# A change to a kernel

A Trainium2 kernel in raw Bass. Each change is traced through the code before it is run; then its result is given, and at the end why.

## The inputs

From the reference program:

~~~python
D_MODEL = 1024
BATCH = 1
SEQ = 512
DEPTH = 1
D_MIX = D_MODEL
ATTN_WIDTH = D_MIX // 2
HEAD_DIM = 64
N_HEADS = ATTN_WIDTH // HEAD_DIM
CONV_WIDTH = D_MIX - ATTN_WIDTH
CONV_GROUPS = CONV_WIDTH // HEAD_DIM
CONV_K = 31
D_IN = 3 * ATTN_WIDTH + N_HEADS + 2 * CONV_WIDTH
D_FF = int(math.ceil((8 * D_MODEL / 3) / 256) * 256)
Q_BLOCK = 128
N_MOD = 6
EPS = 1e-6
DEPTH_2 = 2
N_A_LAYERS = DEPTH_2 // 2
N_B_LAYERS = DEPTH_2 - N_A_LAYERS
M_EXPAND = 2
M_D_INNER = M_EXPAND * D_MODEL
M_HEADDIM = 64
M_HEADS = M_D_INNER // M_HEADDIM
M_GROUPS = 4
M_D_STATE = 128
M_D_CONV = 4
M_CHUNK = 128
M_CONV_DIM = M_D_INNER + 2 * M_GROUPS * M_D_STATE
M_IN_DIM = 2 * M_D_INNER + 2 * M_GROUPS * M_D_STATE + M_HEADS
SB_HEAD_DIM = 64
SB_HEADS = D_MODEL // SB_HEAD_DIM
SB_WIDTH = SB_HEADS * SB_HEAD_DIM
SB_BLOCK = 128
_drawn_inputs = setup_inputs
def setup_inputs(seed=0):
    out = dict(first_inputs(seed))
    for name, value in second_inputs(seed + 1).items():
        if name != "x":
            out[name + "_2"] = value
    return out
def setup_inputs(seed=0):
    import zlib
    import numpy as np
    out = dict(_drawn_inputs(seed))
    spreads = {}
    factors = {'conv_b': 8.0,
     'conv_ln_g': 3.706,
     'conv_ln_b': 8.0,
     'mix_pre_g': 2.847,
     'mix_post_g': 3.576,
     'ffn_pre_g': 2.721,
     'ffn_post_g': 4.053,
     'ada_b': 3.491,
     'ada_b_2': 4.789,
     'norm_g_2': 2.669,
     'm_conv_b_2': 8.0,
     'm_d_2': 11.914,
     'm_norm_g_2': 4.145,
     'kv_ada_b_2': 8.0,
     'kv_norm_g_2': 8.0}
    for name, (base, spread) in spreads.items():
        noise = np.random.default_rng([zlib.crc32(name.encode()), seed]).standard_normal(out[name].shape)
        drawn = base * np.exp(spread * noise) if base else spread * noise
        out[name] = __import__('jax').numpy.asarray(drawn.astype(out[name].dtype))
    for name, factor in factors.items():
        out[name] = (out[name] * factor).astype(out[name].dtype)
    return out
~~~

## The kernel

This version passes the check below. Parts that the changes do not touch are left out, as marked.

~~~python
from contextlib import ExitStack
import numpy as np
import concourse.bass as bass
from concourse import mybir
F32 = mybir.dt.float32
F32R = mybir.dt.float32r
ALU = mybir.AluOpType
ACT = mybir.ActivationFunctionType
AX = mybir.AxisListType
P = 128
S = 512
TB = S // P
D = 1024
KT = D // P
EPS = 1e-6
NEG = -1.0e30
AW = D // 2
HD = 64
H1 = AW // HD
CT = AW // P
CK = 31
DFF = 2816
FT = DFF // P
MI = 2 * D
MT = MI // P
MH = MI // HD
MG = 4
MN = 128
XT = (MI + 2 * MG * MN) // P
MK = 4
H2 = D // HD
SEGS = [("conv", CT), ("q1", AW // 256), ("k1", AW // 256), ("v1", AW // 256), ("wo", KT // 2),
        ("ffn_in", FT), ("ffn_out", FT // 2), ("xbc", XT // 2), ("z", MT // 2), ("m_out", MT // 2),
        ("k2", KT // 2), ("v2", KT // 2), ("q2", KT // 2), ("z2", KT // 2), ("sb_out", KT // 2)]
FIRST = {}
NPAN = 0
for _name, _n in SEGS:
    FIRST[_name] = NPAN
    NPAN += _n
COUNT = dict(SEGS)
MOD = dict(sh1=0, sc1=8, g1=16, sh2=24, sc2=32, g2=40, msh=48, msc=56, mg=64, kvsh=72, kvsc=80, ssh=88,
           ssc=96, sg=104)
NMOD = 112
NADA = NMOD // 2
# ... lines 45 to 50 stand in the diff
                  ("ffn_post", KT), ("conv_w", CT * CK), ("conv_b", CT), ("ln_g", CT), ("ln_b", CT),
                  ("norm2", 2 * KT), ("mconv_w", XT * MK), ("mconv_b", XT), ("m_norm", MT), ("m_d", MT),
                  ("kv_norm", KT), ("final", KT), ("b_f", 1), ("dt_bias", 1), ("a_log", 1)]:
    VEC[_name] = (NVEC, _n)
    NVEC += _n
CST = dict(ident=0, upper=1, neg_after=2, neg_from=3, ones=4)
def at(c, i):
    return c + 2 * i
def pairs(e, n, body):
    if n // 2 >= 2:
        with e.Fori(0, n // 2) as i:
            for u in range(2):
                body(i, u)
    else:
        for i in range(n // 2):
            for u in range(2):
                body(i, u)
    if n % 2:
        body(n // 2, 0)
def build(nc, x_in, panels, ada, vecs, cst, w_f, w_dt, x_kept, ac_rows, out):
    ctx = ExitStack()
    with ctx:
        def sem(name):
            return ctx.enter_context(nc.semaphore(name))
        def sbuf(scope, name, shape, dt=F32):
            return scope.enter_context(nc.sbuf_tensor(name, shape, dt))
# ... lines 77 to 81 left out
        hhi = sbuf(ctx, "hhi", [P, KT, S], F32R)
        hlo = sbuf(ctx, "hlo", [P, KT, S], F32R)
# ... lines 84 to 86 left out
        ada_raw = sbuf(ctx, "ada_raw", [P, 2, KT, 256])
# ... lines 88 to 91 left out
        cs = sbuf(ctx, "cs", [P, 2, KT])
# ... lines 93 to 95 left out
        ps = ctx.enter_context(nc.psum_tensor("ps", [P, 8, S], F32))
        MODB = 4
        ident = consts[:, CST["ident"], :]
        ones = consts[:, CST["ones"], :]
        ident_r = exact[:, CST["ident"], :]
        def v(name, i=None, n=None):
            a, w = VEC[name]
            if i is None:
                return vec[:, a:a + w]
            return vec[:, a + i:a + i + (n or 1)]
# ... lines 106 to 110 left out
        panels_used = sem("panels_used")
        pair_free = [sem("pair_free0"), sem("pair_free1")]
        ada_landed = [sem("ada_landed0"), sem("ada_landed1")]
# ... lines 114 to 116 left out
        acc_ready = sem("acc_ready")
        mod_done = sem("mod_done")
# ... lines 119 to 125 left out
        def load_panel(e, c, i):
            if c + (0 if isinstance(i, int) else 0) >= 2 or not isinstance(i, int):
                e.wait_ge(lo_split, at(c - 1, i))
            e.dma_start(raw[:, c % 2, :, :].rearrange("p t n -> p (t n)"),
                        panels[at(c, i)]).then_inc(w_landed[c % 2], 16)
        def load_ada(e, c, i):
            if c >= ADA_OWN + 2:
                e.wait_ge(acc_ready, at(c - 1, i))
            e.dma_start(ada_raw[:, c % 2, :, :].rearrange("p k n -> p (k n)"),
                        ada[at(c, i)]).then_inc(ada_landed[c % 2], 16)
        def split_hi(e, c, i):
            e.wait_ge(w_landed[c % 2], (c // 2 + i + 1) * 16)
            if c >= 2 or not isinstance(i, int):
                e.wait_ge(panels_used, at(c - 1, i))
            e.activation(whi[:, c % 2, :, :], raw[:, c % 2, :, :], ACT.Copy).then_inc(hi_split, 1)
        def split_lo(e, c, i):
            e.wait_ge(hi_split, at(c + 1, i))
            e.tensor_tensor(wlo[:, c % 2, :, :], raw[:, c % 2, :, :], whi[:, c % 2, :, :].bitcast(F32),
                            ALU.subtract).then_inc(lo_split, 1)
        def ada_reduce(e, c, i, sums=None):
            e.wait_ge(ada_landed[c % 2], (c // 2 + i + 1 - ADA_OWN // 2) * 16)
            which = 0 if c < ADA_C2 else 1
            e.tensor_tensor(ada_raw[:, c % 2, :, :], ada_raw[:, c % 2, :, :],
# ... lines 149 to 155 stand in the diff
                e.tensor_tensor((ada_acc[:, c % 2, :] if sums is None else sums).unsqueeze(1) if width == 1 else part, part,
                                ada_raw[:, c % 2, width:2 * width, :], ALU.add).then_inc(done, 1)
        def ada_columns(e, c, i):
            e.wait_ge(acc_ready, at(c + 1, i))
            for b in range(2):
                col = c * 2 + i * 4 + b
# ... lines 162 to 167 stand in the diff
            e.tensor_tensor(mod[:, lo:hi], ps[:, bank, lo:hi], v("ada_b")[:, lo:hi], ALU.add).then_inc(mod_read, 1)
        PASSES = ((whi, 0), (whi, 1), (wlo, 0))
        def in_panel(e, c, qc, i, src, by_token):
            e.wait_ge(lo_split, at(c + 1, i))
            e.wait_ge(pair_free[qc % 2], qc // 2 + 1 + i)
            for b in range(TB if by_token else 2):
                for k in range(KT):
                    for n, (w, part) in enumerate(PASSES):
                        flags = dict(start=(k == 0 and n == 0), stop=(k == KT - 1 and n == 2))
                        if by_token:
                            o = ps[:, 2 * (qc % 2) + b // 2, (b % 2) * 256:(b % 2) * 256 + 256]
                            mm = e.matmul(o, src[part][:, k, b * P:(b + 1) * P],
                                          w[:, c % 2, 2 * k:2 * k + 2, :], **flags)
                        else:
                            mm = e.matmul(ps[:, 2 * (qc % 2) + b, :], w[:, c % 2, 2 * k + b, :],
                                          src[part][:, k, :], **flags)
            mm.then_inc(panels_used, 1)
        def out_projection(e, name, parts, ready=None):
            c0, n = FIRST[name], COUNT[name]
            per = n // len(parts)
            def panel(c, i, src, k0, first, last):
                e.wait_ge(lo_split, at(c + 1, i))
# ... lines 190 to 197 left out
                mm.then_inc(panels_used, 1)
            for s, src in enumerate(parts):
                lo = 1 if s == 0 else 0
                hi = per - 1 if s == len(parts) - 1 else per
# ... lines 202 to 218 left out
        def stream(e, name, *, load=False, hi=False, lo=False, keep_last=0):
            c0, n = FIRST[name], COUNT[name]
            def step(i, u):
                if load:
                    load_panel(e, c0 + u + 4, i)
                if hi:
                    split_hi(e, c0 + u + 2, i)
                if lo:
                    split_lo(e, c0 + u + 2, i)
            ahead = 4 if load else 2
            whole = min(n, NPAN - ahead - c0)
            if whole == n:
                pairs(e, n - keep_last, step)
            else:
                for k in range(whole):
                    step(k // 2, k % 2)
        def out_block(name, parts):
            with nc.Block() as block:
                @block.sync
                def _(sp):
                    stream(sp, name, load=True, keep_last=1)
                @block.scalar
                def _(act):
                    act.activation(warm[:], ones[:, 0:1], ACT.Sqrt)
                    stream(act, name, hi=True, keep_last=1)
                @block.vector
                def _(dve):
                    stream(dve, name, lo=True, keep_last=1)
                @block.tensor
                def _(pe):
                    out_projection(pe, name, parts)
# ... lines 250 to 252 left out
        warm = sbuf(ctx, "warm", [P, 1])
        ORDER = [7, 6, 0, 1, 2, 3, 4, 5]
        def boundary(post, gate, targets, final=False, mods=None, room=None, panel=None, count=1, split=True,
# ... lines 256 to 263 left out
            with ExitStack() as tmp:
# ... lines 265 to 274 left out
                with nc.Block() as block:
                    if split and panel:
                        @block.sync
                        def _(sp):
                            load_panel(sp, panel[0] + 3, 0)
# ... lines 280 to 301 left out
                    def _(pe):
                        for s in norms:
# ... lines 304 to 310 left out
                            for j in range(KT):
                                pe.wait_ge(*n_("sq_ready", (KT if s and normed else 0) + j + 1))
                                pe.matmul(ps[:, bank, :], ones, sq[:, j % 3, :], start=j == 0,
                                          stop=j == KT - 1).then_inc(N["ss_used"], 1)
                            if late and s == 0:
                                a0, a1, sums = late
                                pe.wait_ge(*n_("std_ready", 1))
                                pe.wait_ge(acc_ready, a1)
# ... lines 319 to 325 stand in the diff
                            c, qc = panel
                            pe.wait_ge(pair_free[qc % 2], qc // 2 + 1)
                            pe.wait_ge(lo_split, c + 1)
# ... lines 329 to 339 left out
                            mm.then_inc(panels_used, 1)
                            for r in range(1, count):
                                in_panel(pe, c + r, qc + r, 0, (thi, tlo), False)
                    @block.vector
                    def _(dve):
                        if mods:
                            read_mod(dve, *mods)
                            dve.wait_ge(mod_read, read_counts[mods])
                        if normed:
                            dve.tensor_tensor(coef[:, 0, :], v(post), m(gate), ALU.mult).then_inc(N["coef_ready"], 1)
                        def target_coefs():
                            for t, (gain, sc, sh, thi, tlo) in enumerate(targets):
                                dve.scalar_tensor_tensor(out=coef[:, 1 + t, :], in0=m(sc), scalar=1.0, in1=gain,
                                                         op0=ALU.add, op1=ALU.mult).then_inc(N["coef_ready"], 1)
# ... lines 354 to 396 left out
                        for t, (gain, sc, sh, thi, tlo) in enumerate(targets):
                            if not t:
                                dve.wait_ge(*n_("coef_ready", normed + nt))
                            def lo(k):
                                n = t * KT + k
                                dve.wait_ge(*n_("hi_ready", n + 1))
                                dve.scalar_tensor_tensor(out=tlo[:, k, :], in0=h0[:, k % 2, :],
                                                         scalar=m(sh)[:, k:k + 1], in1=thi[:, k, :].bitcast(F32),
                                                         op0=ALU.add, op1=ALU.subtract).then_inc(N["lo_ready"], 1)
# ... lines 406 to 415 left out
                    if normed:
                        @block.gpsimd
                        def _(pool):
                            for j in range(0, KT, 2):
                                k = ORDER[j]
                                pool.wait_ge(*n_("scaled", j + 1))
                                pool.tensor_tensor(x[:, k, :], x[:, k, :], y[:, k, :],
                                                   ALU.add).then_inc(N["x_new0"], 1)
                    if final:
                        @block.sync
                        def _(sp):
                            for k in range(KT):
                                sp.wait_ge(*n_("out_ready", k + 1))
                                sp.dma_start(out[k], y[:, k, :]).then_inc(N["out_stored"], 16)
                            sp.wait_ge(N["out_stored"], 16 * KT)
            for name, n in (("y_kept", normed), ("sq_ready", KT * len(norms)), ("ss_used", KT * len(norms)),
                            ("std_ready", len(norms)), ("rs_ready", len(norms)), ("scaled", KT * normed), ("x_new0", KT // 2 * fresh),
# ... lines 433 to 439 stand in the diff
            dve.wait_ge(ws_ready, base + 2)
            dve.tensor_copy(whi_s[:, :, 0:n], raw_s[:, :, 0:n]).then_inc(ws_ready, 1)
            dve.wait_ge(ws_ready, base + 3)
            dve.tensor_tensor(wlo_s[:, :, 0:n], raw_s[:, :, 0:n], whi_s[:, :, 0:n].bitcast(F32),
                              ALU.subtract).then_inc(ws_ready, 1)
        def small_projection(pe, whi_s, wlo_s, ready):
            pe.wait_ge(ws_ready, ready)
            for k in range(KT):
                for n, (w, part) in enumerate(((whi_s, hhi), (whi_s, hlo), (wlo_s, hhi))):
# ... lines 449 to 483 left out
        with ExitStack() as seg:
# ... lines 485 to 519 left out
                def _(act):
                    act.wait_ge(setup, 32)
                    act.activation(cs[:].rearrange("p a b -> p (a b)"), vec[:, 0:2 * KT],
                                   ACT.Silu).then_inc(ada_chain, 1)
                    act.activation(exact[:], consts[:, 0:4, :], ACT.Copy)
                    act.wait_ge(x_landed, 16)
                    for k in range(KT):
                        if k >= 3:
                            act.wait_ge(xss, k - 2)
                        act.activation(xsq[:, k % 3, :], x[:, k, :], ACT.Square).then_inc(xsq_ready, 1)
                    act.wait_ge(xss, KT)
                    act.wait_ge(pair_free[0], 1)
                    act.activation(rs0[:], ps[:, 0, :], ACT.Sqrt, bias=eps[:, 0:1], scale=1.0 / D).then_inc(x_std, 1)
                    split_hi(act, 0, 0)
                    split_hi(act, 1, 0)
                @block.gpsimd
                def _(pool):
                    pool.wait_ge(ada_chain, 1)
                    for c in range(ADA_FIRST):
                        if BY[c] == "P":
                            pool.wait_ge(*landed(c))
                            pool.tensor_tensor(landing(c), landing(c),
                                               cs[:, 0, :].unsqueeze(2).to_broadcast([P, KT, 256]),
                                               ALU.mult).then_inc(first_mul, 1)
# ... lines 544 to 599 left out
            boundary("none", None, [(v("mix_pre"), "sc1", "sh1", hhi, hlo)], mods=(0, ADA_FIRST),
                     panel=(0, 0), split=False, given=rs0[:])
        with ExitStack() as kept:
            macc = sbuf(kept, "macc", [P, 8, 256])
            with ExitStack() as seg:
# ... lines 605 to 615 left out
                sel = sbuf(seg, "sel", [P, H1], F32R)
# ... lines 617 to 622 left out
                ncum = lsq[0:H1, 2, :]
# ... lines 624 to 628 left out
                A = {k: sem("a1_" + k) for k in ("tap", "sel", "lf", "nc_hi", "nc", "qkhi", "hfree",
# ... lines 630 to 633 left out
                a0, w0 = ADA_FIRST, FIRST["wo"]
                DENSE = 7
                scale = HD ** -0.5
                units = [divmod(n, TB) for n in range(NU)]
                PLACE = {4: 4, 5: 6, 6: 8, 7: 5, 8: 7, 9: 9}
# ... lines 639 to 646 stand in the diff
                    j = min(at_hand, key=lambda j: ((j, left[j] - 1) in TAPS[-1:], left[j]))
                    TAPS.append((j, left[j]))
                    left[j] += 1
                TAP_NO = {jt: n for n, jt in enumerate(TAPS)}
                def conv_taps(dve, n0, n1):
                    for n in range(n0, min(n1, len(TAPS))):
                        j, tap = TAPS[n]
                        w = v("conv_w", j * CK + tap)
                        src = u[:, j, tap:tap + S]
                        if tap == 0:
                            dve.tensor_scalar(cv[:, j, :], src, w, v("conv_b", j), ALU.mult,
                                              ALU.add).then_inc(A["tap"], 1)
                        else:
                            dve.wait_ge(A["tap"], TAP_NO[j, tap - 1] + 1)
                            dve.scalar_tensor_tensor(out=cv[:, j, :], in0=src, scalar=w, in1=cv[:, j, :],
                                                     op0=ALU.mult, op1=ALU.add).then_inc(A["tap"], 1)
                with nc.Block() as block:
# ... lines 664 to 673 stand in the diff
                                sp.dma_start(raw[:, j % 2, :, :].rearrange("p t n -> p (t n)"),
# ... lines 675 to 683 stand in the diff
                    def _(pe):
                        for c in range(1, DENSE):
# ... lines 686 to 693 stand in the diff
                            nw = max(nk, 2 * P)
                            if n == 0:
                                pe.wait_ge(pair_free[0], 4)
                                pe.wait_ge(pair_free[1], 4)
                                pe.wait_ge(A["nc"], 2)
                                pe.wait_ge(A["sel"], 3)
# ... lines 700 to 743 left out
                        def project(m):
                            H, r = divmod(m, KT)
                            name, c, b = HALVES[H]
                            if r == 0:
# ... lines 748 to 751 left out
                                else:
                                    pe.wait_ge(pair_free[0], 5)
# ... lines 754 to 765 left out
                            if r == KT - 1:
                                mm.then_inc(A["half"], 1)
                                if b == 1:
                                    pe.sem_inc(panels_used, 1)
# ... lines 770 to 776 left out
                        def mean():
                            pe.wait_ge(A["tap"], len(TAPS))
                            pe.wait_ge(mod_read, read_counts[(10, 12)])
                            for j in range(CT):
                                mm = pe.matmul(ps[:, 4, :], ones, cv[:, j, :], start=j == 0, stop=j == CT - 1)
                            mm.then_inc(A["mean"], 1)
                        def variance():
                            pe.wait_ge(A["centred"], CT)
                            for j in range(CT):
                                pe.wait_ge(A["sq"], j + 1)
                                mm = pe.matmul(ps[:, 4, :], ones, lsq[:, j, :], start=j == 0, stop=j == CT - 1)
# ... lines 788 to 793 stand in the diff
                                for _ in range(half):
                                    project(m)
                                    m += 1
# ... lines 797 to 838 left out
                    def _(act):
                        for s in range(DENSE):
                            pair = s % 2
# ... lines 842 to 912 left out
                        act.activation(lrs[:], ps[:, 4, :], ACT.Sqrt, bias=eps[:, 0:1], scale=1.0 / AW).then_inc(A["std"], 1)
                        split_hi(act, w0 + 2, 0)
                        act.wait_ge(panels_used, 10)
                        for j in range(CT):
                            act.wait_ge(A["scaled"], j + 1)
                            act.activation(lsq[:, j, :], cv[:, j, :], ACT.Silu, bias=v("ln_b", j)).then_inc(A["silu"], 1)
                            act.wait_ge(A["silu"], j + 1)
                            act.activation(hhi[:, CT + j, :], lsq[:, j, :], ACT.Copy).then_inc(A["chi"], 1)
                        act.activation(warm[:], ones[:, 0:1], ACT.Sqrt)
                        for r in range(3, 5):
                            split_hi(act, w0 + r, 0)
                    @block.vector
# ... lines 925 to 935 stand in the diff
                        for s in range(DENSE):
                            pair = s % 2
                            bank = ps[:, 2 * pair:2 * pair + 2, :]
                            if s < 4:
                                dve.wait_ge(sg_ready, s + 1)
                                ins = dve.tensor_tensor(u[:, s, CK - 1:], ps[:, 2 * pair, :], sg[:, pair, :], ALU.mult)
                                ins.then_inc(pair_free[pair], 1)
                                dve.wait_ge(pair_free[pair], s // 2 + 2)
                                if s == 0:
                                    dve.wait_ge(pad_ready, 1)
                            elif s == 4:
                                dve.wait_ge(A["qkhi"], 1)
                                dve.scalar_tensor_tensor(out=qlo[:, 0:2, :], in0=bank, scalar=scale,
                                                         in1=qhi[:, 0:2, :].bitcast(F32), op0=ALU.mult,
                                                         op1=ALU.subtract).then_inc(pair_free[pair], 1)
                            elif s == 5:
                                dve.wait_ge(A["qkhi"], 2)
                                dve.tensor_tensor(klo[:, 0:2, :], bank, khi[:, 0:2, :].bitcast(F32),
                                                  ALU.subtract).then_inc(pair_free[pair], 1)
# ... lines 955 to 957 left out
                            if s == 4:
# ... lines 959 to 968 left out
                                dve.tensor_tensor_scan(ncum, ones[0:H1, 0:1].to_broadcast([H1, S]), nlf, 0.0,
                                                       ALU.mult, ALU.add).then_inc(A["lf"], 1)
# ... lines 971 to 994 left out
                        for n in range(NU + 4):
# ... lines 996 to 1011 left out
                            if n == NU:
                                dve.wait_ge(A["mean"], 1)
                                for j in range(CT):
                                    dve.scalar_tensor_tensor(out=cv[:, j, :], in0=ps[:, 4, :], scalar=-1.0 / AW,
                                                             in1=cv[:, j, :], op0=ALU.mult,
                                                             op1=ALU.add).then_inc(A["centred"], 1)
                        assert done_taps >= len(TAPS)
# ... lines 1019 to 1024 left out
                        split_lo(dve, w0 + 2, 0)
                        for j in range(CT):
                            dve.wait_ge(A["chi"], j + 1)
                            dve.tensor_tensor(hlo[:, CT + j, :], lsq[:, j, :], hhi[:, CT + j, :].bitcast(F32),
                                              ALU.subtract).then_inc(A["clo"], 1)
                        for r in range(3, 5):
                            split_lo(dve, w0 + r, 0)
# ... lines 1032 to 1088 stand in the diff
            assert MH * TB == P
            dtq = sbuf(seg, "dtq", [P, P])
            acq = sbuf(seg, "acq", [P, P])
            state = sbuf(seg, "state", [P, MG, MI // MG])
            dt_seq = sem("dt_seq")
            rows_stored = sem("rows_stored")
# ... lines 1095 to 1101 stand in the diff
                wd_lo = sbuf(tmp, "wd_lo", [P, KT, P], F32R)
                dtt = sbuf(tmp, "dtt", [P, 4, P])
                one_row = sbuf(tmp, "one_row2", [P, P])
# ... lines 1105 to 1107 left out
                xs_ready = sem("xs_ready")
                with nc.Block() as block:
                    @block.sync
# ... lines 1111 to 1127 stand in the diff
                        def step(i, r):
                            pair = (q0 + r) % 2
                            act.wait_ge(panels_used, at(c0 + r + 1, i))
                            for b in range(2):
# ... lines 1132 to 1134 left out
                                act.activation(xbc[:, bass.ds(t, 1), :], ps[:, 2 * pair + b, :], ACT.Identity,
                                               bias=vec[:, bass.ds(bc, 1)],
                                               scale=vec[:, bass.ds(wc, 1)]).then_inc(tap0, 1)
                            split_hi(act, c0 + r + 2, i)
                            act.wait_ge(taps, 6 * r + 6 + i * 12)
                            for half in (1, 0):
                                both = xbc[:, bass.ds(2 * r + i * 4, 2), half * 256:half * 256 + 256]
                                act.activation(both, both, ACT.Silu).then_inc(xs_ready, 1)
                        pairs(act, 4, step)
# ... lines 1144 to 1146 left out
                    def _(dve):
# ... lines 1148 to 1150 left out
                        def step(i, r):
                            pair = (q0 + r) % 2
                            for s in range(1, MK):
                                for b in range(2):
# ... lines 1155 to 1160 left out
                                    ins = dve.scalar_tensor_tensor(
                                        out=xbc[:, bass.ds(t, 1), s:S], in0=ps[:, 2 * pair + b, 0:S - s],
                                        scalar=vec[:, bass.ds(wc, 1)], in1=xbc[:, bass.ds(t, 1), s:S],
                                        op0=ALU.mult, op1=ALU.add)
                                    ins.then_inc(taps, 1)
                            dve.wait_ge(taps, 6 * r + 6 + i * 12)
                            dve.sem_inc(pair_free[pair], 1)
                            split_lo(dve, c0 + r + 2, i)
                        pairs(dve, 4, step)
# ... lines 1170 to 1172 left out
                        dve.tensor_tensor(dtq[:], dtt[:, 2, :], dtt[:, 1, :], ALU.add).then_inc(dt_seq, 1)
                        dve.tensor_scalar(aneg[:, 1:2], aneg[:, 0:1], -1.0, None, ALU.mult).then_inc(dt_seq, 1)
                        dve.wait_ge(dt_seq, 4)
                        dve.tensor_scalar(dtt[:, 3, :], dtq[:], aneg[:, 1:2], None, ALU.mult).then_inc(dt_seq, 1)
                        dve.wait_ge(dt_seq, 5)
# ... lines 1178 to 1194 stand in the diff
            NN = TB * NB
            c0, q0, cm = FIRST["z"], 44, FIRST["m_out"]
            IN_LAYING = [4, 4, 4, 0]
# ... lines 1198 to 1220 left out
            def lo_part(dve, g):
                for t in range(4 * g, 4 * g + 4):
                    hi, lo = hi_lo(t)
                    dve.wait_ge(G["hi"], t + 1)
                    dve.tensor_tensor(lo, xbc[:, t, :], hi.bitcast(F32), ALU.subtract).then_inc(G["lo"], 1)
# ... lines 1226 to 1229 left out
            with ExitStack() as tmp:
# ... lines 1231 to 1251 left out
                with nc.Block() as block:
# ... lines 1253 to 1271 left out
                    def _(pe):
# ... lines 1273 to 1361 left out
                        def m_panel(k):
# ... lines 1363 to 1368 left out
                            for j in range(4):
                                parts = hi_lo(4 * g + j)
# ... lines 1371 to 1384 left out
                    def _(act):
# ... lines 1386 to 1389 left out
                        def take_z(p):
                            pair = (q0 + p) % 2
# ... lines 1392 to 1457 left out
                    def _(pool):
                        for n in range(NN):
                            c, b = n // NB, n % NB
                            pool.wait_ge(M["dec"], n + 1)
                            pool.wait_ge(M["cbm"], c + 1)
                            pool.tensor_tensor(dec[:, n % 2, :, :], dec[:, n % 2, :, :],
                                               cb[:, b // 2, :].unsqueeze(1).to_broadcast([P, HB, P]),
                                               ALU.mult).then_inc(M["mat"], 1)
# ... lines 1466 to 1556 left out
        with ExitStack() as seg:
# ... lines 1558 to 1569 left out
            c0, q0 = FIRST["k2"], 52
# ... lines 1571 to 1590 left out
            with nc.Block() as block:
                @block.sync
                def _(sp):
                    for r in range(2):
                        load_ada(sp, NADA - 2 + r, 0)
                    for j in range(4, 6):
                        sp.wait_ge(lo_split, c0 + j - 1)
                        sp.dma_start(raw[:, (c0 + j) % 2, :, :].rearrange("p t n -> p (t n)"),
                                     panels[place(j)]).then_inc(w_landed[(c0 + j) % 2], 16)
                    sp.dma_start(x_kept, x[:]).then_inc(x_stored, 16)
                    for j in range(6, 20):
                        sp.wait_ge(lo_split, c0 + j - 1)
                        sp.dma_start(raw[:, (c0 + j) % 2, :, :].rearrange("p t n -> p (t n)"),
                                     panels[place(j)]).then_inc(w_landed[(c0 + j) % 2], 16)
                    sp.wait_ge(B["t_done"], NU)
                    sp.wait_ge(B["olo"], KT)
                    sp.dma_start(x[:], x_kept).then_inc(x_back, 16)
                @block.gpsimd
                def _(pool):
                    for r in range(2):
                        ada_reduce(pool, NADA - 2 + r, 0)
                    for n in range(NU):
                        nk = (n % TB + 1) * P
                        pool.wait_ge(B["rest"], n + 1)
                        pool.tensor_tensor(sig[:, n % 3, :, 0:nk], sig[:, n % 3, :, 0:nk],
                                           rest[:, n % 2, :, S - nk + 1:S + 1], ALU.mult).then_inc(B["am"], 1)
                @block.tensor
                def _(pe):
# ... lines 1619 to 1667 left out
                    def project(n, kt):
                        mh, r = divmod(n, STEPS)
                        name, i, b, c = half_of(mh)
                        if r == 0 and kt == 0:
                            if b == 0:
                                pe.wait_ge(lo_split, c + 1)
                            if mh >= 2:
                                before, ib, _, _ = half_of(mh - 2)
# ... lines 1676 to 1749 left out
                def _(act):
                    for j in range(9):
                        pair = (q0 + j) % 2
# ... lines 1753 to 1809 left out
                def _(dve):
                    dve.memset(zero[:], 0.0).then_inc(B["zero"], 1)
                    dve.memset(rest[:, :, :, S:S + 1], 1.0).then_inc(B["zero"], 1)
                    for j in range(9):
                        pair = (q0 + j) % 2
# ... lines 1815 to 1892 left out
def kernel(**inputs):
# ... lines 1894 to 1916 left out
    vectors = dict(
# ... lines 1918 to 1921 left out
        norm2=_tiles(g["norm_g_2"]),
# ... lines 1923 to 1949 left out
~~~

## The check

Each version is built for the chip and then run in the instruction-level simulator with its race detector on. The run must end, and the outputs must be finite and agree with the reference within bounds. A version can fail by a data race, a semaphore race, a deadlock, NaN or inf, wrong values, a read of memory that it has not written, or a refusal by the build. The simulator fills memory that was never written with NaN and refuses most reads of bytes that still belong to an earlier tile.

## Change 1, to the kernel above

~~~diff
--- before.py
+++ after.py
@@ -45,6 +45,7 @@
 ADA_C2 = 24
 ADA_FIRST = 10
 ADA_OWN = 8
+ADA_POOL = 12
 VEC = {}
 NVEC = 0
 for _name, _n in [("c", KT), ("c2", KT), ("ada_b", NMOD), ("mix_pre", KT), ("mix_post", KT), ("ffn_pre", KT),
@@ -149,7 +150,7 @@
                             cs[:, which, :].unsqueeze(2).to_broadcast([P, KT, 256]),
                             ALU.mult).then_inc(ada_mul, 1)
             for width, before, done in ((4, ada_mul, ada_add), (2, ada_add, ada_add2), (1, ada_add2, acc_ready)):
-                e.wait_ge(before, at(c + 1 - ADA_FIRST, i))
+                e.wait_ge(before, at(c + 1 - ADA_POOL, i))
                 if width == 1 and sums is None:
                     e.wait_ge(mod_done, at(c - 1, i))
                 part = ada_raw[:, c % 2, 0:width, :]
@@ -162,6 +163,15 @@
                 mm = e.matmul(ps[:, MODB, col:col + 1] if isinstance(i, int) else ps[:, MODB, bass.ds(col, 1)],
                               ada_acc[:, c % 2, b * P:(b + 1) * P], ones[:, 0:1], start=True, stop=True)
             mm.then_inc(mod_done, 1)
+        def ada_direct(e, c):
+            e.wait_ge(ada_landed[c % 2], (c // 2 + 1 - ADA_OWN // 2) * 16)
+            which = 0 if c < ADA_C2 else 1
+            for b in range(2):
+                for k in range(KT):
+                    mm = e.matmul(ps[:, MODB, 2 * c + b:2 * c + b + 1], ada_raw[:, c % 2, k, b * P:(b + 1) * P],
+                                  cs[:, which, k:k + 1], start=k == 0, stop=k == KT - 1)
+            mm.then_inc(mod_done, 1)
+            e.sem_inc(acc_ready, 1)
         def read_mod(e, a0, a1, bank=MODB):
             e.wait_ge(mod_done, a1)
             lo, hi = 2 * a0, 2 * a1
@@ -319,7 +329,7 @@
                                 for a in range(a0, a1):
                                     for b in range(2):
                                         mm = pe.matmul(ps[:, 7, 2 * a + b:2 * a + b + 1],
-                                                       sums[:, a - a0, b * P:(b + 1) * P], ones[:, 0:1], start=True,
+                                                       sums(a)[:, b * P:(b + 1) * P], ones[:, 0:1], start=True,
                                                        stop=True)
                                     mm.then_inc(mod_done, 1)
                         if panel:
@@ -433,7 +443,7 @@
                             ("x_new1", KT // 2 * fresh), ("h0_ready", KT * nt), ("hi_ready", KT * nt),
                             ("lo_ready", KT * nt), ("coef_ready", nt + normed)):
                 done[name] += n
-        read_counts = {(0, ADA_FIRST): 1, (10, 12): 2, (12, 20): 3, (20, 42): 4, (42, 54): 5, (54, 56): 6}
+        read_counts = {(0, ADA_FIRST): 1, (10, 12): 2, (12, 20): 3, (20, 41): 4, (41, 54): 5, (54, 56): 6}
         def split_small(dve, whi_s, wlo_s, raw_s, n, base):
             for w in (whi_s, wlo_s):
                 dve.memset(w[:].bitcast(F32), 0.0).then_inc(ws_ready, 1)
@@ -639,8 +649,8 @@
                 HALVES = (("q", 7, 0), ("k", 8, 0), ("q", 7, 1), ("k", 8, 1), ("v", 9, 0), ("v", 9, 1))
                 PIECES = [4] * 8 + [5, 5, 6] + [0] * (NU - 11)
                 HALF_AT = {2: 0, 4: 1, 6: 2, 8: 3, 10: 4, 11: 5}
-                DENSE_TAPS = [10, 10, 10, 8, 4, 9, 10]
-                UNIT_TAPS = [4, 5] * 4 + [6] * 3 + [3] * 3 + [0] * 2
+                DENSE_TAPS = [11, 11, 11, 9, 5, 10, 11]
+                UNIT_TAPS = [4, 5] * 4 + [5] * 4 + [0] * 4
                 TAPS, left = [], {j: 0 for j in range(CT)}
                 for n in range(CT * CK):
                     at_hand = [j for j in left if left[j] < CK and n >= sum(DENSE_TAPS[:j])]
@@ -664,10 +674,12 @@
                     @block.sync
                     def _(sp):
                         sp.dma_start(wf_raw[:].rearrange("p k n -> p (k n)"), w_f).then_inc(small_landed, 16)
-                        order = ["w4", "a12", "w5", "a13", "w6", "w7", "w8", "w9", "w10", "w11", "w12", "a14", "w13", "a15",
+                        order = ["w4", "w5", "w6", "w7", "w8", "w9", "w10", "a12", "a13", "w11", "w12", "a14", "w13", "a15",
                                  "a16", "a17", "a18", "w14", "a19", "a20", "w15", "a21", "w16"]
                         for kind, j in ((one[0], int(one[1:])) for one in order):
                             if kind == "a":
+                                if j < 14:
+                                    sp.wait_ge(mod_done, j - 1)
                                 load_ada(sp, j, 0)
                             else:
                                 sp.wait_ge(lo_split, j - 1)
@@ -675,9 +687,12 @@
                                              panels[PLACE.get(j, j)]).then_inc(w_landed[j % 2], 16)
                     @block.gpsimd
                     def _(pool):
-                        for r in range(2):
-                            ada_reduce(pool, a0 + r, 0)
-                        pool.wait_ge(A["tap"], len(TAPS) - 16)
+                        pool.tensor_tensor(sel[:], ident[:, 0:H1], ident[:, 32:32 + H1], ALU.add).then_inc(A["sel"], 1)
+                        for r in (2, 3):
+                            pool.wait_ge(A["sel"], r - 1)
+                            pool.tensor_tensor(sel[:], sel[:].bitcast(F32), ident[:, 32 * r:32 * r + H1],
+                                               ALU.add).then_inc(A["sel"], 1)
+                        pool.wait_ge(A["tap"], len(TAPS))
                         for r in range(2, 10):
                             ada_reduce(pool, a0 + r, 0, macc[:, r - 2, :])
                     @block.tensor
@@ -686,8 +701,6 @@
                             in_panel(pe, c, c, 0, (hhi, hlo), c == 6)
                             if c == 2:
                                 small_projection(pe, wf_hi, wf_lo, 4)
-                            if c in (3, 4):
-                                ada_columns(pe, a0 + c - 3, 0)
                         def logits(n):
                             t, qb = units[n]
                             nk = (qb + 1) * P
@@ -788,6 +801,8 @@
                             mm.then_inc(A["var"], 1)
                         m = 0
                         for n in range(NU + 3):
+                            if n < 2:
+                                ada_direct(pe, a0 + n)
                             if n < NU:
                                 logits(n)
                                 half = (PIECES[n] + 1) // 2
@@ -925,11 +940,6 @@
                     def _(dve):
                         dve.memset(u[:, :, 0:CK - 1], 0.0).then_inc(pad_ready, 1)
                         dve.memset(ncx[:].bitcast(F32), 0.0).then_inc(pad_ready, 1)
-                        dve.tensor_tensor(sel[:], ident[:, 0:H1], ident[:, 32:32 + H1], ALU.add).then_inc(A["sel"], 1)
-                        for r in (2, 3):
-                            dve.wait_ge(A["sel"], r - 1)
-                            dve.tensor_tensor(sel[:], sel[:].bitcast(F32), ident[:, 32 * r:32 * r + H1],
-                                              ALU.add).then_inc(A["sel"], 1)
                         dve.wait_ge(small_landed, 16)
                         split_small(dve, wf_hi, wf_lo, wf_raw, H1, 0)
                         done_taps = 0
@@ -1032,57 +1042,85 @@
                         dve.sem_inc(pair_free[0], 1)
                         dve.sem_inc(pair_free[1], 2)
             boundary("mix_post", "g1", [(v("ffn_pre"), "sc2", "sh2", hhi, hlo)], panel=(FIRST["ffn_in"], 10),
-                     late=(12, 20, macc))
-        with ExitStack() as seg:
-            fhi = sbuf(seg, "fhi", [P, FT, S], F32R)
-            flo = sbuf(seg, "flo", [P, FT, S], F32R)
-            fg = sbuf(seg, "fg", [P, 2, S])
-            g_ready = sem("g_ready")
-            prod_ready = sem("prod_ready")
-            fhi_ready = sem("fhi_ready")
-            flo_ready = sem("flo_ready")
-            c0, q0, a0 = FIRST["ffn_in"], 10, 20
-            parts = [(0, ADA_C2 - a0), (ADA_C2 - a0, FT)]
-            with nc.Block() as block:
-                @block.sync
-                def _(sp):
-                    pairs(sp, FT, lambda i, r: (load_panel(sp, c0 + r + 4, i), load_ada(sp, a0 + r + 2, i)))
-                @block.gpsimd
-                def _(pool):
-                    for lo, hi in parts:
-                        pairs(pool, hi - lo, lambda i, r, lo=lo: ada_reduce(pool, a0 + lo + r, i))
-                @block.scalar
-                def _(act):
-                    def step(i, r):
-                        pair = (q0 + r) % 2
-                        act.wait_ge(panels_used, at(c0 + r + 1, i))
-                        act.activation(fg[:, pair, :], ps[:, 2 * pair, :], ACT.Silu).then_inc(g_ready, 1)
-                        split_hi(act, c0 + r + 2, i)
-                    pairs(act, FT, step)
-                @block.vector
-                def _(dve):
-                    def step(i, r):
-                        pair = (q0 + r) % 2
-                        t = r + i * 2
-                        dve.wait_ge(g_ready, at(r + 1, i))
-                        dve.tensor_tensor(fg[:, pair, :], ps[:, 2 * pair + 1, :], fg[:, pair, :],
-                                          ALU.mult).then_inc(prod_ready, 1)
-                        dve.wait_ge(prod_ready, at(r + 1, i))
-                        dve.tensor_copy(fhi[:, bass.ds(t, 1), :], fg[:, pair, :]).then_inc(fhi_ready, 1)
-                        dve.wait_ge(fhi_ready, at(r + 1, i))
-                        dve.tensor_tensor(flo[:, bass.ds(t, 1), :], fg[:, pair, :],
-                                          fhi[:, bass.ds(t, 1), :].bitcast(F32),
-                                          ALU.subtract).then_inc(pair_free[pair], 1)
-                        split_lo(dve, c0 + r + 2, i)
-                    pairs(dve, FT, step)
-                    read_mod(dve, 20, 42)
-                @block.tensor
-                def _(pe):
-                    pairs(pe, FT - 1, lambda i, r: (in_panel(pe, c0 + 1 + r, q0 + 1 + r, i, (hhi, hlo), False),
-                                                    ada_columns(pe, a0 + r, i)))
-                    ada_columns(pe, a0 + FT - 1, 0)
-            out_block("ffn_out", [(fhi, flo)])
-        boundary("ffn_post", "g2", [(v("norm2", 0, KT), "msc", "msh", hhi, hlo)], panel=(FIRST["xbc"], 32))
+                     late=(12, 20, lambda a: macc[:, a - 12, :]))
+        with ExitStack() as kept:
+            macc2 = sbuf(kept, "macc2", [P, 9, 256])
+            fg = sbuf(kept, "fg", [P, 2, S])
+            def sums(a):
+                if a < 50:
+                    return macc2[:, a - 41, :]
+                return fg[:, (a - 50) // 2, (a % 2) * 256:(a % 2) * 256 + 256]
+            with ExitStack() as seg:
+                fhi = sbuf(seg, "fhi", [P, FT, S], F32R)
+                flo = sbuf(seg, "flo", [P, FT, S], F32R)
+                g_ready = sem("g_ready")
+                prod_ready = sem("prod_ready")
+                fhi_ready = sem("fhi_ready")
+                flo_ready = sem("flo_ready")
+                c0, q0, a0 = FIRST["ffn_in"], 10, 20
+                parts = [(0, ADA_C2 - a0), (ADA_C2 - a0, FT - 1)]
+                with nc.Block() as block:
+                    @block.sync
+                    def _(sp):
+                        pairs(sp, FT - 1, lambda i, r: (load_panel(sp, c0 + r + 4, i), load_ada(sp, a0 + r + 2, i)))
+                        load_panel(sp, c0 + 5, (FT - 2) // 2)
+                    @block.gpsimd
+                    def _(pool):
+                        for lo, hi in parts:
+                            pairs(pool, hi - lo, lambda i, r, lo=lo: ada_reduce(pool, a0 + lo + r, i))
+                    @block.scalar
+                    def _(act):
+                        def step(i, r):
+                            pair = (q0 + r) % 2
+                            act.wait_ge(panels_used, at(c0 + r + 1, i))
+                            act.activation(fg[:, pair, :], ps[:, 2 * pair, :], ACT.Silu).then_inc(g_ready, 1)
+                            split_hi(act, c0 + r + 2, i)
+                        pairs(act, FT, step)
+                    @block.vector
+                    def _(dve):
+                        def step(i, r):
+                            pair = (q0 + r) % 2
+                            t = r + i * 2
+                            dve.wait_ge(g_ready, at(r + 1, i))
+                            dve.tensor_tensor(fg[:, pair, :], ps[:, 2 * pair + 1, :], fg[:, pair, :],
+                                              ALU.mult).then_inc(prod_ready, 1)
+                            dve.wait_ge(prod_ready, at(r + 1, i))
+                            dve.tensor_copy(fhi[:, bass.ds(t, 1), :], fg[:, pair, :]).then_inc(fhi_ready, 1)
+                            dve.wait_ge(fhi_ready, at(r + 1, i))
+                            dve.tensor_tensor(flo[:, bass.ds(t, 1), :], fg[:, pair, :],
+                                              fhi[:, bass.ds(t, 1), :].bitcast(F32),
+                                              ALU.subtract).then_inc(pair_free[pair], 1)
+                            split_lo(dve, c0 + r + 2, i)
+                        pairs(dve, FT, step)
+                        read_mod(dve, 20, 41)
+                    @block.tensor
+                    def _(pe):
+                        pairs(pe, FT - 1, lambda i, r: (in_panel(pe, c0 + 1 + r, q0 + 1 + r, i, (hhi, hlo), False),
+                                                        ada_columns(pe, a0 + r, i)))
+                c0 = FIRST["ffn_out"]
+                with nc.Block() as block:
+                    @block.sync
+                    def _(sp):
+                        for k in range(COUNT["ffn_out"] - 1):
+                            load_panel(sp, c0 + k + 4, 0)
+                            load_ada(sp, 43 + k, 0)
+                        load_ada(sp, 53, 0)
+                    @block.gpsimd
+                    def _(pool):
+                        for a in range(41, 54):
+                            ada_reduce(pool, a, 0, sums(a))
+                    @block.scalar
+                    def _(act):
+                        act.activation(warm[:], ones[:, 0:1], ACT.Sqrt)
+                        stream(act, "ffn_out", hi=True, keep_last=1)
+                    @block.vector
+                    def _(dve):
+                        stream(dve, "ffn_out", lo=True, keep_last=1)
+                    @block.tensor
+                    def _(pe):
+                        out_projection(pe, "ffn_out", [(fhi, flo)])
+            boundary("ffn_post", "g2", [(v("norm2", 0, KT), "msc", "msh", hhi, hlo)], panel=(FIRST["xbc"], 32),
+                     late=(41, 54, sums))
         with ExitStack() as seg:
             xbc, _, y2lo = shared_sbuf(seg, ("xbc", [P, XT, S], F32),
                                        [("y_place", [P, MT, S], F32), ("y2lo", [P, XT - MT, S], F32R)])
@@ -1095,7 +1133,7 @@
             x_stored = sem("x_stored")
             x_back = sem("x_back")
             G = {k: sem("g_" + k) for k in ("z", "gated", "sq", "ss", "std", "rs", "scaled", "hi", "lo")}
-            c0, q0, a0 = FIRST["xbc"], 32, 42
+            c0, q0 = FIRST["xbc"], 32
             with ExitStack() as tmp:
                 wd_raw = sbuf(tmp, "wd_raw", [P, KT, MH])
                 wd_hi = sbuf(tmp, "wd_hi", [P, KT, P], F32R)
@@ -1111,17 +1149,11 @@
                     def _(sp):
                         sp.dma_start(wd_raw[:].rearrange("p k n -> p (k n)"), w_dt).then_inc(small_landed, 16)
                         sp.dma_start(x_kept, x[:]).then_inc(x_stored, 16)
-                        pairs(sp, XT // 2 - 2, lambda i, r: (load_panel(sp, c0 + r + 4, i),
-                                                             load_ada(sp, a0 + r + 2, i)))
-                        for r in range(2):
-                            load_panel(sp, c0 + r + 4, XT // 4 - 1)
+                        pairs(sp, XT // 2, lambda i, r: load_panel(sp, c0 + r + 4, i))
                         sp.wait_ge(dt_seq, 6)
                         for c in range(TB):
                             sp.dma_start(ac_rows[:, c * P:(c + 1) * P],
                                          acq[c * MH:(c + 1) * MH, :]).then_inc(rows_stored, 16)
-                    @block.gpsimd
-                    def _(pool):
-                        pairs(pool, XT // 2, lambda i, r: ada_reduce(pool, a0 + r, i))
                     @block.scalar
                     def _(act):
                         act.activation(aneg[:, 0:1], v("a_log"), ACT.Exp).then_inc(dt_seq, 1)
@@ -1178,17 +1210,14 @@
                         dve.tensor_tensor_scan(acq[:], one_row[:], dtt[:, 3, :], 0.0, ALU.mult,
                                                ALU.add).then_inc(dt_seq, 1)
                         pairs(dve, XT // 2 - 4, lambda i, r: step(i, r + 4))
-                        read_mod(dve, 42, 54)
                     @block.tensor
                     def _(pe):
                         def step(i, r):
                             in_panel(pe, c0 + 1 + r, q0 + 1 + r, i, (hhi, hlo), False)
-                            ada_columns(pe, a0 + r, i)
                         step(0, 0)
                         step(0, 1)
                         small_projection(pe, wd_hi, wd_lo, 8)
                         pairs(pe, XT // 2 - 3, lambda i, r: step(i, 2 + r))
-                        ada_columns(pe, a0 + XT // 2 - 1, 0)
             GH = MH // MG
             HB = 4
             NB = MH // HB
~~~

### Trace

1. Hunks in order.
- `ADA_POOL = 12`; the `ada_reduce` waits now subtract 12.
- New `ada_direct`: PE reads `ada_raw` and `cs`, writes bank 4 columns, raises `mod_done` and `acc_ready`.
- `late` carries a function `sums(a)`.
- `read_counts` keys become (20,41) and (41,54).
- `DENSE_TAPS` and `UNIT_TAPS` are redistributed.
- SP order: a12 and a13 move after w10 and wait on `mod_done`.
- Pool builds `sel` and waits for all taps; chunks 10 and 11 leave Pool, and the PE dense loop loses `ada_columns`. PE runs `ada_direct` at n=0 and n=1. DVE loses the `sel` adds.
- FFN: `macc2` and `fg` go in an outer scope, chunks 20..40 are handled in ffn_in, and 41..53 in a custom ffn_out block feeding a late boundary.
- The xbc segment drops all its ada work.

2. Tap tables. DENSE is 11+11+11+9+5+10+11 = 68. UNIT is 36+20 = 56 over 16 entries, as before. The total is 124 = CT*CK, so `assert done_taps >= len(TAPS)` can hold. Channel j becomes available at n ≥ 0, 11, 22, 33. The first 11 taps are all channel 0, below 31, so `min` never sees an empty list. Each tap after tap 0 of its channel still waits on `TAP_NO[j, tap-1] + 1`.

3. `ada_direct(10)`: it waits for `ada_landed[0] >= (5+1-4)*16 = 32`, the formula `ada_reduce` used. Chunk 8 gives 16 and chunk 10 gives 32. The first `load_ada` in this block is a12, so chunks 10 and 11 were issued earlier, in lines left out. The operands are `ada_raw[:, 0, k, 128 cols]` and `cs[:, 0, k:k+1]`, both F32 in SBUF with 128 partitions; the output is [128,1] in bank 4, columns 20 and 21. Each column is a closed start/stop group of 8 before the next opens, so the bit clearing that a `first_mm` does over its bank (the Trainium skill, PSUM page) destroys no open partial. The sum over k and partitions equals the old multiply, adds and ones-matmul.

4. Is slot 0 overwritten while PE reads it? SP waits `mod_done >= j - 1` = 11 before a12. That increment is attached to the last matmul, and the skill's TensorE page says matmuls complete in program order. So the trailing `e.sem_inc(acc_ready, 1)`, which marks dispatch only, is not what protects the bytes. a13 waits for `mod_done` 12. Both slots close there.

5. Can Pool's increment stand in for PE's on `acc_ready`? The wait of a13 is for 12. Pool could raise 11 to 12 with chunk 12 only after `pool.wait_ge(A["tap"], len(TAPS))`. The DVE reaches tap 124 at unit 11, since 68+36 = 104 taps end with unit 7 and four units of 5 follow. PE's increment for chunk 11 precedes `logits(1)` in PE's stream. The exact DVE wait per unit is left out, but unit 11 consumes PE results far beyond n=1. SP also waits for `mod_done` 12 first. No ambiguity is visible.

6. SP order against deadlock. w10 needs `lo_split` 9, that is, panels 0..8 split; the hi split of 8 needs `panels_used` 7, met by the dense phase. a12 needs PE at n=0 and a13 needs n=1. PE's first two units project m 0..7, all from panel 7, so they need neither w10 nor later ones. a14 waits for `acc_ready` 13, hence for all taps; w13 queues behind it but serves only wo. Nothing up to unit 11 needs w13. No cycle is printed.

7. Where is `read_mod(dve, 10, 12)`? Its line is left out. It now cannot finish before PE reaches n=1. If it stood inside the dense loop it would block the DVE too early; just before or inside the unit loop it is harmless as long as PE's n=0 trip needs no DVE unit work. The printed bank 4 consumer, `mean()`, waits for `mod_read`. This stays a residual risk.

8. `sel` on Pool: SBUF only, elementwise on the same partitions, with semaphore waits 1 and 2 between the steps. `pe.wait_ge(A["sel"], 3)` guards the read. `ident` comes from an earlier segment. The old DVE statements are gone, so the count stays 3.

9. Reduce counts. Chunk 12 waits for `ada_mul >= 1`, the first increment on that semaphore now that 10 and 11 bypass it. Chunk 20 waits for 9. With Fori, c=24 and i=8 give 40, which waits for 29. `acc_ready` is still c+1, because PE supplied 11 and 12. Chunk 20 waits for `mod_done` 19; the late boundary brought 20.

10. ffn_in loops. `pairs(21)` on SP loads ada 22..41 in the Fori, then body(10,0) loads 42 and panel 38; the extra `load_panel(c0 + 5, 10)` is panel 39, as the old last trip was. Pool handles 20..23, then 24..40 (17 items, last i=8). PE columns run over 20..40, the last at columns 80 and 81. `mod_done` is 41, which is what `read_mod(dve, 20, 41)` needs. Load 42 waits for `acc_ready` 41, met by chunk 40.

11. ffn_out. SP loads panels 40..49 and ada 43..52, then 53. Load 43 waits for 42, given by Pool's chunk 41. That reduce waits for `ada_landed[1]` = 17*16, and odd loads 9..41 number 17. With `sums` given, no `mod_done` wait exists, so Pool does not wait on PE directly. `lo_split` 39 for panel 40 comes from the lo stream's first step. Final `acc_ready` is 54. Chunks 41..49 fill `macc2` 0..8; 50..53 fill the four halves of `fg`. Are late `fg` reads of ffn_in in the way? That block has ended, and no one but Pool uses `fg` in this one.

12. Late boundary. PE waits for `acc_ready` 54, writes bank 7 columns 82..107 and raises `mod_done` 13 times, from 41 to 54. The key (41,54) exists with count 5. `g2` (40..47), `msh` and `msc` (48..63) and `mg` (64..71) lie below 82 and are already read. `kvsh` starts at 72, `kvsc` and the stick-breaking columns follow; they are used later. The DVE side of late is left out but already serves (12,20).

13. Space in ffn: hhi/hlo 32768, x 16384, raw/whi/wlo 49152, ada_raw 16384, ada_acc 2048, consts and exact 4608, vec 1932, mod 448, cs 64 make 123788. With fhi/flo 90112 and fg 4096 that is 217996; `macc2` adds 9216, giving 227212 against 229376 in 224 KiB. The passing version already exceeded 212992, so the 16 KiB scratch is not withheld here. At most about 2 KiB remains for the small unseen tensors. It is tight but fits. The sizes of x and some others are inferred from use.

14. xbc: `pairs(sp, 12)` gives panel offsets 4..15, the same as ten plus two. Its removed `read_mod` has its data from step 12. In k2, load 54 waits for 53, load 55 for 54, and the reduces wait for `mod_done` 53 and 54. All are met. `c0` is reassigned only after the first FFN block exits.

15. Weighing: no printed line gives a failure. The riskiest access is the DMA of a12/a13 over `ada_raw` while PE reads it directly, closed by `sp.wait_ge(mod_done, j - 1)`. The unseen place of `read_mod(10, 12)` and the small SBUF margin keep some doubt. The forecast is a pass.

Verdict before the run: it passes the check (chance of passing: 80 in 100).

### Result

The version passed the check.

## Why change 1 passed

A near version failed with a data race:

~~~text
RaceCondition: Single-core race (core 0)
WRITE(ada_raw) without proper synchronization with prior op READ(ada_raw) which is PE instruction #437, but this WRITE is only synchronized with PE instructions through #436. The current op is SDMA packets on HWDGE queue of SP (qSPDynamicHW) engines 0,1,2,3,4,5,6,7,8,9,10,11,12,13,14,15 (#27 on engine 0).
Prior Instruction I-918 :  PE Matmult wait:S[ada_landed0]>=32 out=[dt.float32@ps_set+2068:[[4096, 128], [1, 1]]] in=[dt.float32@cs_set:[[16, 128], [1, 1]], dt.float32@ada_raw_set:[[4096, 128], [1, 128]]] start_tensor_calc=True stop_tensor_calc=False tile_size=(128, 128) tile_position=(0, 0) 
[cut]
~~~

From that version to this one:

~~~diff
--- before.py
+++ after.py
@@ -46,4 +46,5 @@
 ADA_FIRST = 10
 ADA_OWN = 8
+ADA_POOL = 12
 VEC = {}
 NVEC = 0
@@ -150,5 +151,5 @@
                             ALU.mult).then_inc(ada_mul, 1)
             for width, before, done in ((4, ada_mul, ada_add), (2, ada_add, ada_add2), (1, ada_add2, acc_ready)):
-                e.wait_ge(before, at(c + 1 - ADA_FIRST, i))
+                e.wait_ge(before, at(c + 1 - ADA_POOL, i))
                 if width == 1 and sums is None:
                     e.wait_ge(mod_done, at(c - 1, i))
@@ -678,4 +679,6 @@
                         for kind, j in ((one[0], int(one[1:])) for one in order):
                             if kind == "a":
+                                if j < 14:
+                                    sp.wait_ge(mod_done, j - 1)
                                 load_ada(sp, j, 0)
                             else:
~~~

The weakest place is the reload of `ada_raw`. `ada_direct` makes PE read chunks 10 and 11 there, and `load_ada` for 12 and 13 refills the same halves. `load_ada` itself waits only for `acc_ready` 11 and 12, raised by `e.sem_inc(acc_ready, 1)`. The PSUM page of the Trainium skill states the deciding rule: the sequencer waits for earlier instructions to be dispatched, not to complete, so such an increment is no completion signal.

The near version relied on that increment alone. Its message names the pair: the SP DMA write of `ada_raw` against PE #437, ordered only through #436. The printed matmul waits for `S[ada_landed0]>=32` and writes element 2068 = 4 × 512 + 20, with start True and stop False. That is the first matmul of `ada_direct(pe, 10)`.

The new `sp.wait_ge(mod_done, j - 1)` waits for 11 and 12. Those increments ride on the last matmul of each chunk, and the TensorE page says matmuls complete in program order, so all 16 reads have ended.

The same step also sets `ADA_POOL = 12`. Pool now multiplies chunk 12 first, so it waits for `ada_mul` 1. With `ADA_FIRST` it would wait for 3 after one increment, and Pool would hang; no run shows that fault alone. The simulator pass does not test the chip.

The trace in hindsight. The forecast was right. Step 4 decided it: it set aside the trailing `sem_inc` as dispatch only and closed the overwrite with `mod_done` on the last matmul, the line whose absence raced. Step 9 closed the shifted count. Step 7 rested on the unprinted place of `read_mod(dve, 10, 12)`, step 12 on the left-out DVE side, and step 13 on inferred shapes, with at most 229376 - 227212 = 2164 bytes left for unseen tensors. The pass settles these three doubts for the build and the simulator only.

To carry over. When a reader of a reused buffer moves to PE, check that the refill waits on an increment attached to its last matmul or a later one (or to a drain), and not on a trailing `sem_inc` alone; when the first producer steps leave an engine, recount the base of each wait on that engine's own semaphores.
